# A change to a kernel

A Trainium2 kernel in raw Bass. Each change is traced through the code before it is run; then its result is given, and at the end why.

## The inputs

From the reference program:

~~~python
D_MODEL = 1024
BATCH = 1
SEQ = 256
DEPTH = 2
HEAD_DIM = 64
DIFF_W = (D_MODEL * 3 // 8)
DELTA_W = (D_MODEL * 3 // 8)
CONV_CH = D_MODEL - DIFF_W - DELTA_W
DIFF_HEADS = DIFF_W // HEAD_DIM
DIFF_DIM = HEAD_DIM // 2
DELTA_HEADS = DELTA_W // HEAD_DIM
CONV_WIDTH = 31
SHORT_CONV = 3
CHUNK = 64
Q_BLOCK = 128
D_FF = 4 * D_MODEL
IN_W = 2 * CONV_CH + 3 * DIFF_W + 4 * DELTA_W + 4 * DELTA_HEADS
NORM_EPS = 1e-6
GRID_W = 64
CTX_LEN = 256
N_MIXERS = 2
N_MLA_LAYERS = (DEPTH + N_MIXERS - 1) // N_MIXERS
N_POOL_LAYERS = DEPTH // N_MIXERS
MLA_HEADS = 8
QK_NOPE_DIM = 128
QK_ROPE_DIM = 64
V_HEAD_DIM = 128
Q_LORA_RANK = 384
KV_LORA_RANK = 256
MLA_IN_DIM = Q_LORA_RANK + KV_LORA_RANK + QK_ROPE_DIM
ROPE_THETA = 10000.0
POOL_WINDOWS = (2, 4, 8, 16)
N_POOL_GROUPS = 4
POOL_GROUP_DIM = D_MODEL // N_POOL_GROUPS
PEER_HEADS = 8
PEER_N_KEYS = 128
PEER_N_EXPERTS = PEER_N_KEYS * PEER_N_KEYS
PEER_QUERY_DIM = 256
PEER_HALF = PEER_QUERY_DIM // 2
PEER_TOPK = 16
def setup_inputs(seed=0):
    out = dict(first_inputs(seed))
    for name, value in second_inputs(seed + 1).items():
        if name != "x":
            out[name + "_2"] = value
    return out
def setup_inputs(seed=0):
    import zlib
    import numpy as np
    out = dict(_drawn_inputs(seed))
    spreads = {}
    factors = {'conv_ln_b': 4.242,
     'ctx_2': 8.0,
     'c_ctx_2': 6.676,
     'b_mod_2': 3.368,
     'mla_w_in_2': 2.962,
     'mla_q_norm_2': 8.0,
     'mla_kv_norm_2': 8.0,
     'mla_w_uq_2': 5.65,
     'mla_w_ukv_2': 2.893,
     'mla_w_o_2': 2.788,
     'pool_scale_2': 5.185}
    for name, (base, spread) in spreads.items():
        noise = np.random.default_rng([zlib.crc32(name.encode()), seed]).standard_normal(out[name].shape)
        drawn = base * np.exp(spread * noise) if base else spread * noise
        out[name] = jnp.asarray(drawn.astype(out[name].dtype))
    for name, factor in factors.items():
        out[name] = (out[name] * factor).astype(out[name].dtype)
    return out
~~~

## The kernel

This version passes the check below. Parts that the changes do not touch are left out, as marked.

~~~python
from contextlib import ExitStack
import math
import numpy as np
import concourse.bass as bass
from concourse import mybir
F32 = mybir.dt.float32
F32R = mybir.dt.float32r
U32 = mybir.dt.uint32
BF16 = mybir.dt.bfloat16
ALU = mybir.AluOpType
ACT = mybir.ActivationFunctionType
AX = mybir.AxisListType
P = 128
S = 256
TB = S // P
D = 1024
KT = D // P
DEPTH = 2
HD = 64
CONV_CH, CONV_W = 256, 31
PADC = CONV_W // 2
DH, NMAP, DD = 6, 12, 32
GH = 6
PAIRS = GH // 2
CHUNK = 64
MATS = 2 * GH * TB
GRP = 2 * TB
BLOCKS = GH * CHUNK
F_FF = 4096
RING = 4
SLOT = 2048
SPLIT = KT * S + 4 * D
BANK = 512
NBANK = 4
CTX = 256
MH, NOPE, ROPE, VD = 8, 128, 64, 128
QR, KVR = 384, 256
NK = 128
PH, TOPK = 8, 16
HH = 2 * PH
WINDOWS = (2, 4, 8, 16)
ALPHA = (2.0 * DEPTH) ** 0.25
NEG = -3.4e38
MIX_SLOTS, FF_SLOTS = 2 + 12 + 4, F_FF // P
Z_SLOTS, Z_BANK, BD = 12, 4, 24 + 384
LAYER_SLOTS = MIX_SLOTS + FF_SLOTS
# ... lines 47 to 53 stand in the diff
MOD_CHUNKS = 3
MOD_OPS = KT * (MOD_CHUNKS + 1)
MOD_COLS = 48 + 16
MOD_EARLY = 10
MOD_END = (KT * (MOD_CHUNKS + 1) + MOD_CHUNKS + 1, KT * (2 * MOD_CHUNKS + 1) + MOD_CHUNKS + 1)
class Stream:
    def __init__(self):
        self.base, self.before, self.prior = {}, {}, {}
        g, loads, last = 0, [0] * RING, [None] * RING
        order = []
        for _ in range(DEPTH):
            order += [("mix", MIX_SLOTS), ("ff", FF_SLOTS)]
        peer = lambda l: [(f"qk{l}", QK_SLOTS), (f"early{l}", HALF_SLOTS), (f"exp{l}", EXP_SLOTS), (f"late{l}", HALF_SLOTS)]
        order += [("mla", MLA_SLOTS)] + peer(0) + [("pool", POOL_SLOTS)] + peer(1)
        self.order = order
        seen = {}
        for seg, n in order:
            rep = seen.get(seg, 0)
            seen[seg] = rep + 1
            if rep == 0:
                self.base[seg], self.before[seg] = g, list(loads)
            if rep == 1:
                self.per_layer = [a - b for a, b in zip(loads, self.before[seg])] if seg == "mix" else self.per_layer
            for pos in range(n):
                r = self.ring(seg, pos)
                if pos < RING:
                    self.prior[(seg, rep, pos)] = last[r]
                last[r] = g
                loads[r] += 1
                g += 1
    def ring(self, seg, pos):
        return (pos + (seg[:5] == "early") + FF_RING * (seg == "ff")) % RING
    def loaded(self, seg, pos, lay=None):
        r = self.ring(seg, pos)
        n = 16 * (self.before[seg][r] + pos // RING + 1)
        return n if lay is None else lay * (16 * self.per_layer[r]) + n
    def used(self, seg, pos, lay=None):
        n = self.base[seg] + pos + 1
        return n if lay is None else lay * LAYER_SLOTS + n
STREAM = Stream()
class Jobs:
    def __init__(self, jobs):
        self.n = len(jobs)
        self.at, self.who, self.nth = {}, [], []
        total = {"act": 0, "dve": 0}
        for i, (key, who) in enumerate(jobs):
            assert key not in self.at, key
            self.at[key] = i
            total[who] += 1
            self.who.append(who)
            self.nth.append(total[who])
        self.total = total
    def sems(self, ctx, nc, name):
        self.filled = ctx.enter_context(nc.semaphore(f"{name}_bank_filled"))
        self.read = {w: ctx.enter_context(nc.semaphore(f"{name}_bank_read_{w}")) for w in ("act", "dve")}
        self.next = {"pe": 0, "act": 0, "dve": 0}
        return self
    def _at(self, it, per, n):
        return n if it is None else it * per + n
    def give(self, pe, key, it=None):
        i = self.at[key]
        assert i == self.next["pe"] % self.n, (key, i, self.next["pe"])
        self.next["pe"] += 1
        if i >= NBANK:
            w = self.who[i - NBANK]
            pe.wait_ge(self.read[w], self._at(it, self.total[w], self.nth[i - NBANK]))
        return i % NBANK
    def take(self, eng, who, key, it=None):
        i = self.at[key]
        assert self.who[i] == who and self.nth[i] - 1 == self.next[who] % self.total[who], (key, who)
        self.next[who] += 1
        eng.wait_ge(self.filled, self._at(it, self.n, i + 1))
        return i % NBANK
    def evac(self, eng, key, it=None):
        i = self.at[key]
        w = self.who[i]
        eng.wait_ge(self.read[w], self._at(it, self.total[w], self.nth[i]))
    def peek(self, eng, key, it=None):
        i = self.at[key]
        eng.wait_ge(self.filled, self._at(it, self.n, i + 1))
        return i % NBANK
# ... lines 135 to 138 left out
def layer_jobs():
# ... lines 140 to 166 left out
    j += [(("h2", i), "dve") for i in range(4)]
# ... lines 168 to 172 left out
    def at(self, n=None, it=None):
# ... lines 174 to 177 left out
    def __init__(self, eng, sem, per, it=None):
        self.eng, self.sem, self.per, self.it, self.n = eng, sem, per, it, 0
# ... lines 180 to 208 left out
COLUMNS = (-0.5, 1e-6, 1e-5, 1.0 / D, 1.0 / HD)
# ... lines 210 to 219 left out
def constants():
# ... lines 221 to 253 left out
    cols = np.tile(np.array([COLUMNS]), (P, 1))
# ... lines 255 to 257 left out
    out = [mats[m] for m in MATRICES[:3]] + [cols] + [mats[m] for m in MATRICES[3:]] + [in_chunk(m) for m in CHUNKED]
# ... lines 259 to 274 left out
def plan_memory(nc, ctx, k):
# ... lines 276 to 278 left out
    k.alias = lambda name, at, n: nc.alloc_sbuf_tensor_at(name, [P, n], F32R, offset=start + 4 * (RING * SLOT + at), align_bytes=4)
    k.psum = [ctx.enter_context(nc.psum_tensor(f"bank{i}", [P, BANK], F32)) for i in range(8)]
    a = Arena(k.sb)
    k.ring = [ring[:, i * SLOT:(i + 1) * SLOT] for i in range(RING)]
    ring_r = k.alias("ring_r", -RING * SLOT, RING * SLOT)
    k.ring_r = [ring_r[:, i * SLOT:(i + 1) * SLOT] for i in range(RING)]
    k.x = a.take(TB, D)
    k.hT_r = shaped(k.alias("hT_r", a.off, KT * S)[:, :], KT, S)
    k.hT = a.take(KT, S)
    k.stat = a.take(16)
    k.zero = a.take(64).bitcast(BF16)
    k.zero_row = a.take(256).bitcast(BF16)
    k.const = a.take(C_POOL)
    k.c = {m: k.const[:, i * P:(i + 1) * P] if i < 3 else k.const[:, C_LATE + (i - 3) * P:C_LATE + (i - 2) * P]
           for i, m in enumerate(MATRICES)}
    k.cc = {m: k.const[:, C_CHUNKED + i * CHUNK:C_CHUNKED + (i + 1) * CHUNK] for i, m in enumerate(CHUNKED)}
    k.head_sum = shaped(k.const[:, C_SUM:C_SPREAD], 6, 12)
    k.head_spread = k.const[0:12, C_SPREAD:C_SPREAD + 6 * P]
    k.dist = shaped(k.const[:, C_DIST:C_COS], TB, S)
    k.cos, k.sin = k.const[:, C_COS:C_SIN], k.const[:, C_SIN:C_POOL]
    k.minus_half, k.eps6, k.eps5, k.inv_d, k.inv_hd = (k.const[:, C_COL + i:C_COL + i + 1] for i in range(5))
    k.free = a.off
    k.late = k.free - (C_POOL - C_LATE)
    b = Arena(k.sb, k.free)
    b.take(8 * MATS * P)
    flat = [k.sb[:, k.free + i * MATS * P:k.free + (i + 1) * MATS * P] for i in range(8)]
    stack = lambda at: shaped(k.sb[:, k.free + at:k.free + at + MATS * CHUNK], MATS, CHUNK)
    k.D2 = stack(0)
    k.AT, _, k.DM, k.DT, k.EB, k.E, k.A, k.AQT = (stack(11008 + i * MATS * CHUNK) for i in range(8))
    k.LT, k.Y = k.DM, k.DT
    k.T, k.TT = k.EB, k.E
    k.prob = k.sb[:, k.free:k.free + NMAP * TB * S].rearrange("p (m q k) -> p m q k", m=NMAP, q=TB)
    k.ATd = [shaped(flat[2][:, i * 512:(i + 1) * 512], TB, S) for i in range(2)]
    k.qkd = shaped(flat[2][:, 1024:1024 + 1536], 6, S)
    at = lambda i, n: k.sb[:, k.free + i:k.free + i + n]
    k.od, k.dv, k.od2 = (shaped(at(8704 + i * 768, 768), TB, 384) for i in range(3))
    k.raw = shaped(at(11008, 9 * 258), 9, 258)
    k.sq = shaped(at(14080, 1536), 6, S)
    k.rn = at(20224, S)[0:12, :]
    k.post = [at(i * D, D) for i in range(2)]
    k.diag_r = shaped(at(18432, TB * P), TB, P)
    k.csig = shaped(at(23296, 512), 2, S)
    k.nwT = shaped(at(6144, 1536), 2, TB, PAIRS, P)
    k.junk = [at(20480 + i * 512, 512) for i in range(4)]
    k.tmp512 = [at(22528 + i * 512, 512) for i in range(4)]
    k.ff_at = k.free
    k.ff_hi = k.free + MATS * P
    k.cxc, k.crs = shaped(at(23808, 512), 2, S), at(24320, S)
    k.o2 = shaped(at(9216, 768), TB, 384)
    k.sT = b.take(9, S)
    k.zsT = b.take(3, S)
    k.Kn, k.Vn = b.take(TB, 384), b.take(TB, 384)
    k.o = k.Kn
    k.mix_h = [shaped(k.alias(f"mix_h{i}", b.off + i * KT * S, KT * S)[:, :], KT, S) for i in range(2)]
    k.kbg, k.kdec, k.vb = b.take(2, TB, 384), b.take(2, TB, 384), b.take(2, TB, 384)
    mix_w = [k.alias(f"mix_w{i}", k.free + i * SLOT, SLOT)[:, :] for i in range(4)]
    k.mix_high = {i: mix_w[n % 4] for n, i in enumerate(SPLIT_MIX)}
    k.st = b.take(2, PAIRS, P)
    scan = b.take(768)
    k.qse, k.v = at(3072, 384), at(3456, 384)
    k.cpad = shaped(scan[:, 0:2 * (S + 2 * PADC)], 2, S + 2 * PADC)
    k.cacc = b.take(2, S)
    k.csq = k.cacc
    k.ba = b.take(TB, 24)
    k.ga = b.take(TB, GH * 2)
    k.gb = b.take(TB, GH * 2)
    k.ge = b.take(TB, GH * 2)
    k.g = b.take(TB, GH * 2)
    k.beta = b.take(TB, GH * 2)
    k.gsum_c = b.take(TB, 24)
    k.eg = b.take(TB, GH * 2)
    k.ekd = b.take(TB, GH * 2)
    k.beg = b.take(TB, GH * 2)
    k.gl = b.take(4, 6)
    k.mx = b.take(NMAP, TB)
    k.ssum = b.take(NMAP, TB)
    k.rsum = b.take(NMAP, TB)
    k.negA = b.take(12)
    k.lam = b.take(8)
    k.lprod = b.take(2, 32)
    k.sub = b.take(1)
    k.onorm = b.take(12)
    k.mod_at = b.off - (MOD_CHUNKS + 1) * SLOT
    k.vec = b.take(VCOLS)
    k.row = b.take(RCOLS)
    k.cin = b.take(16 + 96)
# ... lines 365 to 370 stand in the diff
def group_cols(v, tb, dr, hp):
    return v[:, tb, dr * GH + hp:dr * GH + hp + 5:2]
class Release:
    def __init__(self, k):
        self.k, self.owed = k, 0
    def owe(self):
        self.owed += 1
    def pay(self, ins):
        if self.owed:
            ins.then_inc(self.k.weights_used, self.owed)
            self.owed = 0
def slot(k, pe, seg, pos, lay=None):
    r = STREAM.ring(seg, pos)
    pe.wait_ge(k.weights_loaded[r], STREAM.loaded(seg, pos, lay))
    return k.ring[r]
def pe_transpose_x(k, pe, J, key, lay, n, rel=None):
    banks = [J.give(pe, (key, i), lay) for i in range(4)]
    for tb in range(TB):
        pe.wait_ge(k.h_scaled.sem, k.h_scaled.at(n + tb + 1, lay))
        for i in range(4):
            for kk in range(2):
                t = pe.matmul(k.psum[banks[i]][:, kk * S + tb * P:kk * S + (tb + 1) * P],
                              k.x[:, tb, (2 * i + kk) * P:(2 * i + kk + 1) * P], k.diag_r[:, tb, :], start=True, stop=True)
                if rel is not None:
# ... lines 395 to 403 stand in the diff
        if rel is not None:
            rel.pay(m)
def mix_split(lay, i):
    return lay * MIX_SPLITS + SPLIT_MIX.index(i) + 2
def dve_mix_low(k, v, lay, i):
    r = STREAM.ring("mix", 2 + i)
    v.wait_ge(k.w_high_ready, mix_split(lay, i))
    v.tensor_tensor(k.ring_r[r], k.ring[r], k.mix_high[i].bitcast(F32), ALU.subtract).then_inc(k.w_low_ready, 1)
def act_mix_high(k, a, lay, i):
    r = STREAM.ring("mix", 2 + i)
    a.wait_ge(k.weights_loaded[r], STREAM.loaded("mix", 2 + i, lay))
    a.activation(k.mix_high[i], k.ring[r], ACT.Copy).then_inc(k.w_high_ready, 1)
def pe_layer(k, pe, lay):
    J, c, ps, rel = k.J1, k.c, k.psum, Release(k)
    wait = lambda sig, n=None: pe.wait_ge(sig.sem, sig.at(n, lay))
    pe_transpose_x(k, pe, J, "h", lay, 0)
    J.evac(pe, ("h", 2), lay)
    J.evac(pe, ("h", 3), lay)
    slots = []
    for tb in range(TB):
        b = J.give(pe, ("bd", tb), lay)
        for kt in range(KT):
            if len(slots) < 2 and kt % 4 == 0:
                slots.append(slot(k, pe, "mix", kt // 4, lay))
            m = pe.matmul(ps[b][:, 0:BD], k.hT[:, kt, tb * P:(tb + 1) * P], slots[kt // 4][:, (kt % 4) * BD:(kt % 4 + 1) * BD],
                          start=kt == 0, stop=kt == KT - 1)
            if tb == 1 and kt == 3:
                m.then_inc(k.weights_used, 1)
        m.then_inc(J.filled, 1)
    rel.owe()
    def project(i, key):
        if i in SPLIT_MIX:
            pe.wait_ge(k.w_low_ready, mix_split(lay, i))
            r = STREAM.ring("mix", 2 + i)
        else:
            w = slot(k, pe, "mix", 2 + i, lay)
        b = J.give(pe, key, lay)
        for half in range(1 if key == ("s", 4) else 2):
            for kt in range(KT):
                to, cols = ps[b][:, half * S:(half + 1) * S], slice(half * 1024 + kt * P, half * 1024 + (kt + 1) * P)
                if i in SPLIT_MIX:
                    m = pe_three(pe, to, (k.mix_high[i][:, cols], k.ring_r[r][:, cols]), (k.mix_h[0][:, kt, :], k.mix_h[1][:, kt, :]),
                                 kt == 0, kt == KT - 1)
                else:
                    m = pe.matmul(to, w[:, cols], k.hT[:, kt, :], start=kt == 0, stop=kt == KT - 1)
                if kt == 0:
                    rel.pay(m)
        m.then_inc(J.filled, 1)
        rel.owe()
    project(0, "cg")
    project(1, "ca")
    pe.wait_ge(k.const_loaded, 16)
    wait(k.g_ready)
    b = J.give(pe, "gc", lay)
    for tb in range(TB):
        rel.pay(pe.matmul(ps[b][:, tb * 24:tb * 24 + 6], c["tri_f"], k.g[:, tb, 0:6], start=True, stop=True))
        pe.matmul(ps[b][:, tb * 24 + 6:tb * 24 + 12], c["tri_b"], k.g[:, tb, 6:12], start=True, stop=True)
        m = pe.matmul(ps[b][:, tb * 24 + 12:tb * 24 + 24], c["same"], k.g[:, tb, :], start=True, stop=True)
    m.then_inc(J.filled, 1)
    b = J.give(pe, "gl", lay)
    for hp in range(2):
        for ch in range(4):
            tb, par = ch // 2, ch % 2
            cols = k.g[:, tb, :].rearrange("p (d a h) -> p d a h", d=2, h=2)[:, :, :, hp]
            m = pe.matmul(ps[b][hp * 64:hp * 64 + 64, ch * 6:ch * 6 + 6], c["same"][:, par * 64:par * 64 + 64], cols,
                          start=True, stop=True)
    m.then_inc(J.filled, 1)
    def decay_rows(g):
        dr, tb = groups()[g]
        b = J.give(pe, ("gr", g), lay)
        for h in range(GH):
            for par in range(2):
                rows = slice(par * 64, par * 64 + 64)
                m = pe.matmul(ps[b][rows, h * 64:h * 64 + 64], k.g[rows, tb, dr * GH + h:dr * GH + h + 1].to_broadcast([64, 64]),
                              c["tri_b" if dr else "tri_f"][rows, rows], start=True, stop=True)
        m.then_inc(J.filled, 1)
    for i in range(5):
        project(2 + i, ("s", i))
# ... lines 482 to 615 left out
            pe_transpose_heads(k, pe, J, "yd", k.od, lay)
    J.evac(pe, ("tyt", len(LEVELS) - 1, GRP - 1), lay)
    wait(k.kv_scaled)
    for dr in range(2):
        banks = [J.give(pe, ("w", dr, par), lay) for par in range(2)]
        for tb in range(TB):
            for p in range(PAIRS):
                for hp, par in ((0, 0), (1, 1), (1, 0), (0, 1)):
                    rows, h, at = slice(par * 64, par * 64 + 64), 2 * p + hp, tb * PAIRS + p
                    m = pe.matmul(ps[banks[par]][hp * 64:hp * 64 + 64, at * 64:at * 64 + 64],
                                  k.kbg[rows, dr, tb, h * HD:(h + 1) * HD], k.TT[rows, GH * groups().index((dr, tb)) + h, :],
                                  start=True, stop=True)
                    if (tb, p) == (TB - 1, PAIRS - 1) and hp != par:
                        m.then_inc(J.filled, 1)
    def out_kt(kt, tbs=range(TB)):
        w = slot(k, pe, "mix", 14 + kt // 2, lay)
        for tb in tbs:
            for half in range(2):
                d = kt % 2 * D + half * 512
                m = pe.matmul(ps[4 + 2 * tb + half][:, :], k.hT[:, kt, tb * P:(tb + 1) * P], w[:, d:d + 512],
                              start=kt == OUT_ORDER[0], stop=kt == OUT_ORDER[-1])
        return m
    J.evac(pe, ("yd", 1), lay)
    J.evac(pe, ("qk", 1), lay)
    for n in range(4):
        where = [(n // 2, n % 2), (1 - n // 2, 1 - n % 2)]
        if n == 0:
            J.evac(pe, ("w", 1, 1), lay)
            wait(k.state_zeroed)
        else:
            J.evac(pe, ("kv", n - 1, 1), lay)
        b = J.give(pe, ("v", n), lay)
        for dr, (tb, par) in enumerate(where):
            rows = slice(par * 64, par * 64 + 64)
            for h in range(GH):
                m = pe.matmul(ps[b][rows, h * HD:(h + 1) * HD], k.TT[rows, GH * groups().index((dr, tb)) + h, :],
                              k.vb[rows, dr, tb, h * HD:(h + 1) * HD], start=h == 0, stop=False, skip_group_check=True)
            if n:
                for p in range(PAIRS):
                    m = pe.matmul(ps[b][rows, p * P:(p + 1) * P], k.nwT[:, dr, tb, p, rows], k.st[:, dr, p, :],
                                  start=False, stop=False, skip_group_check=True)
        m.then_inc(J.filled, 1)
        if n:
            b = J.give(pe, ("qs", n), lay)
            for dr, (tb, par) in enumerate(where):
                rows = slice(par * 64, par * 64 + 64)
                for p in range(PAIRS):
                    m = pe.matmul(ps[b][rows, p * P:(p + 1) * P], k.sT[:, p, tb * P + par * 64:tb * P + par * 64 + 64],
                                  k.st[:, dr, p, :], start=True, stop=True)
            m.then_inc(J.filled, 1)
        J.evac(pe, ("v", n), lay)
        if n < 3:
            for dr, (tb, par) in enumerate(where):
                rows = slice(par * 64, par * 64 + 64)
                b = J.give(pe, ("kv", n, dr), lay)
                for p in range(PAIRS):
                    m = pe.matmul(ps[b][:, p * P:(p + 1) * P], k.kdec[rows, dr, tb, p * P:(p + 1) * P],
                                  k.v[rows, p * P:(p + 1) * P], start=True, stop=True)
                m.then_inc(J.filled, 1)
        b = J.give(pe, ("ao", n), lay)
        for dr, (tb, par) in enumerate(where):
            rows = slice(par * 64, par * 64 + 64)
            for h in range(GH):
                m = pe.matmul(ps[b][rows, h * HD:(h + 1) * HD], k.AQT[rows, GH * groups().index((dr, tb)) + h, :],
                              k.v[rows, h * HD:(h + 1) * HD], start=True, stop=True)
        m.then_inc(J.filled, 1)
        if n == 0:
            wait(k.z_read)
        if n < 3:
            out_kt(OUT_ORDER[n])
    wait(k.conv_out)
    out_kt(OUT_ORDER[3])
    out_kt(OUT_ORDER[4]).then_inc(k.weights_used, 2)
    wait(k.o_ready)
    pe_transpose_heads(k, pe, J, "yx", k.o, lay)
    J.evac(pe, ("yx", 1), lay)
    out_kt(OUT_ORDER[5]).then_inc(k.weights_used, 1)
    for tb in range(TB):
# ... lines 694 to 700 stand in the diff
        X = k.FF
        pe.wait_ge(X.u_split, X.base(lay) + 1)
        J.evac(pe, ("h2", [J.at[("h2", i)] % NBANK for i in range(4)].index(0)), lay)
        hi, lo = (lambda kt: X.uh[0][:, kt * P:(kt + 1) * P]), (lambda kt: X.ring_r[0][:, kt * P:(kt + 1) * P])
        for kt in range(KT):
            if kt % 2 == 0:
                wait(k.h_high, kt // 2 + 1)
            for w in (hi, lo):
                pe.matmul(ps[0][:, 0:S], w(kt), X.hh[:, kt, :], start=(kt, w) == (0, hi), stop=False)
        for kt in range(KT):
            if kt % 2 == 0:
                J.evac(pe, ("h2", kt // 2), lay)
            m = pe.matmul(ps[0][:, 0:S], hi(kt), k.hT_r[:, kt, :], start=False, stop=kt == KT - 1)
        m.then_inc(X.up, 1)
    pe_experts(k, pe, FF_SLOTS, k.FF, lay, k.y_ff, first_up, by_block=True)
    if lay == 0:
        pe_mod(k, pe, J, "mod", lay, 0, MOD_COLS)
        J.evac(pe, "mod", lay)
def pe_mod(k, pe, J, key, lay, c0, c1):
    pe.wait_ge(k.mod_added, MOD_END[lay])
    b = J.give(pe, key, lay if key == "mod" else None)
    for t in range(c0, c1):
        chunk, at = (1 + t // 16, t % 16) if t < 48 else (0, t - 48)
        m = pe.matmul(k.psum[b][:, t - c0:t - c0 + 64], k.mod_sum[:, chunk, at * P:(at + 1) * P], k.c["ones"][:, 0:64], start=True, stop=True)
    m.then_inc(J.filled, 1)
def pe_transpose_heads(k, pe, J, key, src, lay):
    for i in range(2):
        b = J.give(pe, (key, i), lay)
        for kk in range(2 if i == 0 else 1):
            for tb in range(TB):
                m = pe.transpose(k.psum[b][:, kk * S + tb * P:kk * S + (tb + 1) * P],
                                 src[:, tb, (2 * i + kk) * P:(2 * i + kk + 1) * P], k.c["ident"])
        m.then_inc(J.filled, 1)
def pe_experts(k, pe, n, X, lay, done, first, late=None, before_last=None, by_block=False):
    ps = k.psum
    base = X.base(lay)
    def up(u, j):
        pe.wait_ge(X.u_split, j)
        for kt in range(KT):
            hi, lo = X.uh[u % 2][:, kt * P:(kt + 1) * P], X.ring_r[u][:, kt * P:(kt + 1) * P]
            for i, (w, h) in enumerate(((hi, X.hh), (hi, k.hT_r), (lo, X.hh))):
                m = pe.matmul(ps[u][:, 0:S], w, h[:, kt, :], start=(kt, i) == (0, 0), stop=(kt, i) == (KT - 1, 2))
        m.then_inc(X.up, 1)
    def down(u, j, last=False):
        pe.wait_ge(X.v_split, j)
        pe.wait_ge(X.weighted, j)
        for tb in range(TB):
            t = slice(tb * P, (tb + 1) * P)
            for half in range(2):
                d = slice(half * 512, (half + 1) * 512)
                hi, lo = X.vh[u % 2][:, d], X.ring_r[u][:, D + half * 512:D + (half + 1) * 512]
                for g, w in ((X.gh[u % 2], hi), (X.gh[u % 2], lo), (X.gl[u % 2], hi)):
                    m = pe.matmul(ps[4 + 2 * tb + half][:, :], g[:, t], w, start=False, stop=False, skip_group_check=True)
            if last and tb < TB - 1:
                m.then_inc(done.sem, 1)
        m.then_inc(k.weights_used, 1)
    first()
    with pe.Fori(0, n // 4 - 1) as i:
        for u in range(4):
            up((u + 1) % 4, base + i * 4 + (u + 2))
            down(u, base + i * 4 + (u + 1))
    for u in range(4):
        if u < 3:
            up(u + 1, base + (n - 4 + u + 2))
        down(u, base + (n - 4 + u + 1), by_block and u == 3)
    for t in range(0 if late is None else EARLY):
        r, half, j = t // 2 % RING, t % 2, late * EARLY + t + 1
        if t == EARLY - 1:
            before_last()
        pe.wait_ge(k.late_split, j)
        pe.wait_ge(k.late_weighted, j)
        for tb in range(TB):
            rows = slice(tb * P, (tb + 1) * P)
            for d in range(2):
                hi = X.late_vh[t % 4][:, d * 512:(d + 1) * 512]
                lo = k.ring_r[r][:, half * D + d * 512:half * D + (d + 1) * 512]
                for g, w in ((X.gh[t % 2], hi), (X.gh[t % 2], lo), (X.gl[t % 2], hi)):
# ... lines 778 to 785 left out
def dve_evac_h(k, v, J, key, col, lay):
    for i in (1, 3):
        b = J.take(v, "dve", (key, i), lay)
        for kk in range(2):
            kt = 2 * i + kk
            m = v.tensor_scalar(k.hT[:, kt, :], k.psum[b][:, kk * S:(kk + 1) * S], k.vec[:, col + kt:col + kt + 1], None, ALU.mult)
        m.then_inc(J.read["dve"], 1)
def dve_post(k, v, st, lay, which, acc, done):
    v.wait_ge(k.post_loaded, lay * 32 + 32)
    half_of = lambda t, half: t[:, half * 512:(half + 1) * 512]
    def weighted(tb):
        v.wait_ge(acc.sem, acc.at(tb + 1, lay))
        second = (which, tb) == (0, 1)
        for half in (0, 1) if second else (1, 0):
            if half == 0 or second:
                v.wait_ge(k.y_squares.sem, k.y_squares.at(4 * which + 2 * tb + half + 1, lay))
            v.tensor_tensor(k.tmp512[2 * tb + half], k.psum[4 + 2 * tb + half][:, :], half_of(k.post[which], half), ALU.mult)\
             .then_inc(k.y_weighted.sem, 1)
    def added(tb):
# ... lines 805 to 809 left out
    if which == 0:
        for tb in range(TB):
            weighted(tb)
            added(tb)
    else:
        for step in (weighted, added):
# ... lines 816 to 828 left out
def dve_experts(k, v, seg, n, X, lay, factor, static=False, squared=False, aside=None):
# ... lines 830 to 902 left out
def dve_layer(k, v, sd, lay):
    J, c, ps = k.J1, k.c, k.psum
# ... lines 905 to 1033 left out
        for at, t, n in spans:
# ... lines 1035 to 1155 left out
    for i in range(4):
        wait(k.h_high, i + 1)
        b = J.take(v, "dve", ("h2", i), lay)
# ... lines 1159 to 1185 left out
def act_squares_x(k, a, lay, n, parts, done=None, at=None):
# ... lines 1187 to 1192 left out
def act_evac_h(k, a, J, key, col, lay):
    for i in (0, 2):
        b = J.take(a, "act", (key, i), lay)
        for kk in range(2):
            kt = 2 * i + kk
            m = a.activation(k.hT[:, kt, :], k.psum[b][:, kk * S:(kk + 1) * S], ACT.Copy, scale=k.vec[:, col + kt:col + kt + 1])
        m.then_inc(J.read["act"], 1)
def act_y_squares(k, a, lay, which, tb, acc):
    a.wait_ge(acc.sem, acc.at(tb + 1, lay))
    for half in range(2):
# ... lines 1203 to 1205 left out
        a.activation(k.junk[i], k.psum[4 + i][:, :], ACT.Square, scale=D ** -0.5,
                     accum_out=k.stat[:, 2 + i:3 + i]).then_inc(k.y_squares.sem, 1)
def act_evac_mod(k, a, J, key, lay, c0, c1):
    b = J.take(a, "act", key, lay if key == "mod" else None)
    a.activation(k.mod_raw[:, lay, c0:c1], k.psum[b][:, 0:c1 - c0], ACT.Copy).then_inc(J.read["act"], 1)
def act_layer(k, a, lay):
    J, ps = k.J1, k.psum
# ... lines 1213 to 1341 left out
    for i in range(4):
        b = J.peek(a, ("h2", i), lay)
# ... lines 1344 to 1363 left out
def act_experts(k, a, seg, n, X, lay, func, static=False, squared=False):
# ... lines 1365 to 1368 left out
    def tile(i, u, last=False):
        j = base + i * 4 + (u + 1)
        a.wait_ge(X.up, j)
        a.activation(X.r[u % 2], k.psum[u][:, 0:S], func).then_inc(X.acted, 1)
# ... lines 1373 to 1392 left out
    J, c = k.J1, k.c
# ... lines 1394 to 1439 left out
    def used(pos, lay, seg="mix"):
# ... lines 1441 to 1446 left out
    for lay in range(DEPTH):
# ... lines 1448 to 1529 left out
def plan_memory2(k):
# ... lines 1531 to 1560 left out
    high = lambda name, at, n: k.alias(name, at, n)[:, :]
# ... lines 1562 to 1590 left out
    high = lambda name, at, n: k.alias(name, at, n)[:, :]
# ... lines 1592 to 1594 left out
    assert n.off + KT * S + 2 * SLOT <= k.block1_end - DEPTH * MOD_COLS
# ... lines 1596 to 1602 left out
def pe_transpose(k, pe, J, key, src, it=None, ready=None, at=None, warm=False):
    banks = [J.give(pe, (key, i), it) for i in range(4)]
    for tb in range(TB):
        if warm and tb:
            pe_warm(k, pe, SCORE_BANK, WARM_BLOCK[1])
        if ready is not None:
            pe.wait_ge(ready.sem, at(tb))
        for i in range(4):
            for kk in range(2):
                t = pe.transpose(k.psum[banks[i]][:, kk * S + tb * P:kk * S + (tb + 1) * P],
# ... lines 1613 to 1615 left out
def pe_row(k, pe, J, sig, it=None):
    pe.wait_ge(k.diag_ready.sem, sig)
    for i in range(2):
        b = J.give(pe, (("g", i)), it)
        pe.matmul(k.psum[b][:, :], k.c["ones"], k.diag[:, 4 * i:4 * i + 4, :], start=True, stop=True).then_inc(J.filled, 1)
def pe_out(k, pe, seg, pos0, src):
    for s in range(4):
        w = slot(k, pe, seg, pos0 + s)
        for tb in range(TB):
            for kk in range(2):
                kt = 2 * s + kk
                for half in range(2):
                    m = pe.matmul(k.psum[4 + 2 * tb + half][:, :], src[:, kt, tb * P:(tb + 1) * P],
# ... lines 1629 to 1632 left out
    pe.matmul(k.psum[0][:, 0:64], k.zero[:, :], k.zero_row[:, 0:64], start=True, stop=True).then_inc(k.y2_acc.sem, 1)
# ... lines 1634 to 1638 left out
def pe_out_three(k, pe, seg, pos0, src, w_high, done):
    for s in range(4):
        w = k.ring_r[STREAM.ring(seg, pos0 + s)]
        pe.wait_ge(k.w_low_ready, MLA_FIRST + done + s + 1)
        for tb in range(TB):
            for kk in range(2):
                kt = 2 * s + kk
                for half in range(2):
                    cols = slice(kk * D + half * 512, kk * D + (half + 1) * 512)
                    m = pe_three(pe, k.psum[4 + 2 * tb + half][:, :], [t[:, tb * P:(tb + 1) * P] for t in src(kt)],
                                 (w_high[pos0 + s][:, cols], w[:, cols]), kt == 0, kt == KT - 1)
# ... lines 1650 to 1652 left out
    pe.matmul(k.psum[0][:, 0:64], k.zero[:, :], k.zero_row[:, 0:64], start=True, stop=True).then_inc(k.y2_acc.sem, 1)
def pe_mla(k, pe):
    J, c, ps = k.J2, k.c, k.psum
# ... lines 1656 to 1714 left out
    for h in range(MH):
        b = J.give(pe, ("uk", h))
        for kt in range(2):
            cols = slice(h * 256 + kt * P, h * 256 + (kt + 1) * P)
            m = pe_three(pe, ps[b][:, :], (hi[:, cols], lo[:, cols]), (k.kv_high[:, kt, :], k.kv_low[:, kt, :]), kt == 0, kt == 1)
# ... lines 1720 to 1723 left out
    for i in range(8):
        tok, half = slice(i // 2 * P, (i // 2 + 1) * P), i % 2
        b = J.give(pe, ("uv", i))
        for kt in range(2):
            cols = slice(kt * D + half * 512, kt * D + (half + 1) * 512)
            m = pe_three(pe, ps[b][:, :], (k.kv_high[:, kt, tok], k.kv_low[:, kt, tok]), (hi[:, cols], lo[:, cols]), kt == 0, kt == 1)
# ... lines 1730 to 1774 left out
def pe_peer(k, pe, l):
    J, c, ps = k.J3, k.c, k.psum
    if l:
        pe_warm(k, pe, (k.J4.at[("g", 1)] + 1) % NBANK, WARM_BLOCK[0])
# ... lines 1779 to 1842 left out
    for g in range(W_GROUPS):
        if g == J.at[("eu", EARLY_SELECT - 1)] % NBANK:
# ... lines 1845 to 1884 left out
def pe_pool(k, pe):
    J, ps = k.J4, k.psum
    pe_warm(k, pe, (k.J3.at[("g", 1)] + 1) % NBANK, WARM_BLOCK[0])
# ... lines 1888 to 1922 left out
def mod_evac(k, eng, J, who, key, dst, shift, scale, it=None):
    for i in range(4):
# ... lines 1925 to 1927 left out
        for kk in range(2):
            kt = 2 * i + kk
            src = k.psum[b][:, kk * S:(kk + 1) * S]
# ... lines 1931 to 1938 left out
def dve_post_norm(k, v, sd, J, n, acc, at, it=None):
# ... lines 1940 to 1944 left out
    for tb in range(TB):
        v.wait_ge(acc.sem, acc.at(at + tb + 1))
        for half in range(2):
            t = k.ptmp[half]
            xs = k.x[:, tb, half * 512:(half + 1) * 512]
            sd.link(v.tensor_tensor(t, k.psum[4 + 2 * tb + half][:, :], k.gbc[:, half * 512:(half + 1) * 512], ALU.mult))
# ... lines 1951 to 1969 left out
def dve_affine_scale(k, v, sd, J, n, it=None):
# ... lines 1971 to 1979 left out
def dve_h_columns(k, v, sd, ns, done):
    cols = ((0, SC2, SH2), (1, SC1, SH1), (1, SC2, SH2))
    for n in ns:
        l, scale, shift = cols[n]
# ... lines 1984 to 2004 left out
def dve_mla(k, v, sd):
    J, ps = k.J2, k.psum
# ... lines 2007 to 2112 left out
        for at, rows, n in ((0, slice(0, FULL_ROWS), TOPK), (FULL, slice(FULL_ROWS, TOPK), PART_COLS)):
# ... lines 2114 to 2156 left out
    J = k.J3
# ... lines 2158 to 2215 left out
def dve_pool(k, v, sd):
    J = k.J4
# ... lines 2218 to 2238 left out
    for g in (1, 3):
        b = J.take(v, "dve", ("gp", g))
        for dt in range(2):
            m = v.tensor_scalar(k.hT[:, 2 * g + dt, :], k.psum[b][:, dt * S:(dt + 1) * S],
# ... lines 2243 to 2245 left out
def act_gate_row(k, a, J, n, it=None):
    for i in range(2):
        a.dma_start((k.lng, k.lnb)[i], k.dram["ln"][n:n + 1, i * D:(i + 1) * D].to_broadcast([P, D])).then_inc(k.ln_loaded, 16)
    for i in range(2):
        b = J.take(a, "act", ("g", i), it)
        a.activation(k.gbc[:, i * 512:(i + 1) * 512], k.psum[b][:, :], ACT.Copy).then_inc(J.read["act"], 1)
def act_keys(k, a, l):
    a.dma_start(k.keys, k.dram["w2"][KEY_SLOTS[l]]).then_inc(k.keys_loaded, 16)
def act_mla(k, a, sa):
    J, ps = k.J2, k.psum
# ... lines 2256 to 2308 left out
def act_peer(k, a, sa, l):
    J = k.J3
# ... lines 2311 to 2313 left out
    def query(h):
        b = J.take(a, "act", ("q", h), l)
        a.activation(k.qT[:, 2 * h:2 * h + 2, :], shaped(k.psum[b][:, :], 2, S), ACT.Copy).then_inc(J.read["act"], 1)
    def score(h):
        b = J.take(a, "act", ("s", h), l)
        a.activation(k.s[:, :, 2 * h:2 * h + 2, :], shaped(k.psum[b][:, :], TB, 2, NK), ACT.Copy).then_inc(J.read["act"], 1)
# ... lines 2320 to 2323 left out
    def early_up(t):
        b = J.take(a, "act", ("eu", t), l)
        a.activation(k.early[:, t, :], k.psum[b][:, 0:S], ACT.Gelu).then_inc(J.read["act"], 1)
# ... lines 2327 to 2348 left out
    for i, (arr, n) in enumerate(((0, 2), (2, 1))):
        b = J.take(a, "act", ("rt", i), l)
        a.activation(k.rT[:, arr:arr + n, :], shaped(k.psum[b][:, 0:n * S], n, S), ACT.Copy).then_inc(J.read["act"], 1)
# ... lines 2352 to 2354 left out
    for g in range(W_GROUPS):
# ... lines 2356 to 2358 left out
        a.activation(k.W[:, 4 * g:4 * g + 4, :], shaped(k.psum[g % 4][:, :], 4, P), ACT.Copy).then_inc(k.w_read, 1)
        e = g // 4
        if g % 4 == 3:
# ... lines 2362 to 2365 left out
            a.activation(k.early2[i], k.psum[4 + e % 4][:, 0:S], ACT.Gelu).then_inc(k.up_read, 1)
# ... lines 2367 to 2379 left out
def act_pool(k, a, sa):
    J = k.J4
# ... lines 2382 to 2387 left out
    for i in range(4):
        b = J.take(a, "act", ("z", i))
        a.activation(k.zp[:, 2 * i:2 * i + 2, 8:8 + S], shaped(k.psum[b][:, :], 2, S), ACT.Copy).then_inc(J.read["act"], 1)
    for g in (0, 2):
        b = J.take(a, "act", ("gp", g))
        for dt in range(2):
            m = a.activation(k.hT[:, 2 * g + dt, :], k.psum[b][:, dt * S:(dt + 1) * S], ACT.Copy,
# ... lines 2395 to 2439 left out
class Pass:
    def __init__(self, k, ctx, nc, name, n, at, hi, shift=0):
# ... lines 2442 to 2446 left out
        hidden = k.alias(f"{name}_hidden", at, 4 * S)
        self.gh, self.gl = ([hidden[:, (2 * j + i) * S:(2 * j + i + 1) * S] for i in range(2)] for j in range(2))
        high = k.alias(f"{name}_high", hi, SPLIT)
        self.hh = shaped(high[:, 0:KT * S], KT, S)
        flat = k.sb[:, hi:hi + SPLIT]
        self.back = [flat[:, KT * S + s * 512:KT * S + (s + 1) * 512] for s in range(RING)]
# ... lines 2453 to 2458 left out
def build(nc, dram, out, upto=9):
    with ExitStack() as ctx:
# ... lines 2461 to 2514 left out
        k.diag_ready = sig("diag_ready", 4)
        k.y2_acc = sig("y2_acc", 4)
        k.x2_done = sig("x2_done", 8)
        k.ln_var = sig("ln_var", 8)
        k.ln_rstd = sig("ln_rstd", 8)
        k.y_exp = sig("y_exp", 4)
        k.sel_ready = sig("sel_ready", 2)
        k.gate2_arg = sig("gate2_arg", 2)
        k.gate2_exp = sig("gate2_exp", 2)
        k.c_ready = sem("c_ready")
        k.mod_ready = sem("mod_ready")
        k.h_columns = sem("h_columns")
        k.mla_loaded = sem("mla_loaded")
        k.z_squares = sem("z_squares")
        k.cq_ready = sem("cq_ready")
        k.ckv_ready = sem("ckv_ready")
        k.rope_ready = sem("rope_ready")
        k.s_max = sem("s_max")
        k.s_filled = sem("s_filled")
        k.s_read = sem("s_read")
        k.p_ready = sem("p_ready")
        k.hot_ready = sem("hot_ready")
        k.w_filled = sem("w_filled")
        k.w_read = sem("w_read")
        k.early_out = sem("early_out")
        k.early2_out = [sem(f"early2_out{i}") for i in range(4)]
        k.hh_ready = sem("hh_ready")
        k.w_high_ready, k.w_low_ready = sem("w_high_ready"), sem("w_low_ready")
        k.up_filled, k.up_read = sem("up_filled"), sem("up_read")
        k.early_back = [sem(f"early_back{r}") for r in range(RING)]
        k.late_g, k.late_g_high, k.late_weighted = sem("late_g"), sem("late_g_high"), sem("late_weighted")
        k.late_v_high, k.late_split, k.late_down = sem("late_v_high"), sem("late_split"), sem("late_down")
        k.spill = nc.dram_tensor("spill", (SELECT_GROUPS + BUILD_GROUPS, P, 4 * S), F32, kind="Internal").ap()
        k.pooled_ready = sem("pooled_ready")
        k.ln_loaded = sem("ln_loaded")
        k.keys_loaded = sem("keys_loaded")
        k.zp_cleared = sem("zp_cleared")
        k.dve2_step = sem("dve2_step")
        k.pool2_step = sem("pool2_step")
        k.dve_step = sem("dve_step")
        k.act_step = sem("act_step")
        k.pool_step = sem("pool_step")
        k.weights_used = sem("weights_used")
        k.params_loaded = sem("params_loaded")
        k.post_loaded = sem("post_loaded")
        k.start_loaded = sem("start_loaded")
        k.const_loaded = sem("const_loaded")
        k.zeroed = sem("zeroed")
        k.stored = sem("stored")
        k.counts_loaded = sem("counts_loaded")
        k.mod_added = sem("mod_added")
        k.mod_loaded = [sem(f"mod_loaded{c}") for c in range(MOD_CHUNKS)]
        k.ctx_loaded = sem("ctx_loaded")
        k.c_loaded = sem("c_loaded")
        k.sums_zeroed = sig("sums_zeroed", 1)
        k.weights_loaded = [sem(f"weights_loaded{r}") for r in range(RING)]
        k.J1 = Jobs(layer_jobs()).sems(ctx, nc, "layer")
        k.J2 = Jobs(mla_jobs()).sems(ctx, nc, "mla")
        k.J3 = Jobs(peer_jobs()).sems(ctx, nc, "peer")
        k.J4 = Jobs(pool_jobs()).sems(ctx, nc, "pool")
        k.PX = Pass(k, ctx, nc, "peer_pass", EXP_SLOTS, k.exp_at, k.late)
        k.FF = Pass(k, ctx, nc, "ff", FF_SLOTS, k.ff_at, k.ff_hi, FF_RING)
        block = ctx.enter_context(nc.Block())
        @block.sync
        def _(sp):
            sp.dma_start(k.x[:, :, :], dram["x"].rearrange("(t p) d -> p t d", p=P)).then_inc(k.start_loaded, 16)
            sp.dma_start(k.const[:, 0:C_LATE], dram["const"][:, 0:C_LATE]).then_inc(k.start_loaded, 16)
            sp_layers(k, sp)
            if upto > 1:
                sp_second(k, sp, upto)
            if upto == 1:
                sp.wait_ge(k.x_done.sem, k.x_done.at(None, 1))
            else:
                sp.wait_ge(k.x2_done.sem, 7 if upto > 4 else 2 * (upto - 1))
            for tb in range(TB):
                if upto > 4 and tb:
                    sp.wait_ge(k.x2_done.sem, 8)
                sp.dma_start(out[tb * P:(tb + 1) * P, :], k.x[:, tb, :]).then_inc(k.stored, 16)
# ... lines 2593 to 2599 stand in the diff
                pe_layer(k, pe, lay)
            if upto > 1:
                pe_mla(k, pe)
            if upto > 2:
                pe_peer(k, pe, 0)
            if upto > 3:
                pe_pool(k, pe)
            if upto > 4:
                pe_peer(k, pe, 1)
        @block.vector
# ... lines 2610 to 2615 stand in the diff
            for lay in range(DEPTH):
                dve_layer(k, v, sd, lay)
            if upto > 1:
                dve_mla(k, v, sd)
            if upto > 2:
                dve_peer(k, v, sd, 0)
            if upto > 3:
                dve_pool(k, v, sd)
            if upto > 4:
                dve_peer(k, v, sd, 1)
        @block.scalar
        def _(a):
            a.dma_start(k.cin[:, :], dram["c_in"]).then_inc(k.c_loaded, 16)
            for lay in range(DEPTH):
                act_layer(k, a, lay)
            if upto > 1:
                act_mla(k, a, None)
            if upto > 2:
                act_peer(k, a, None, 0)
            if upto > 3:
                act_pool(k, a, None)
            if upto > 4:
                act_peer(k, a, None, 1)
        @block.gpsimd
        def _(p):
            p.wait_ge(k.start_loaded, 32)
            for lay in range(DEPTH):
                pool_layer(k, p, lay)
            st2 = Steps(p, k.pool2_step, 0)
            for n in range(min(upto, 5) - 1):
                pool_ln_rstd(k, p, st2, n)
def tiles_t(w):
    kk, m = w.shape
    return w.reshape(kk // P, P, m // P, P).transpose(2, 1, 0, 3).reshape(m // P, P, kk)
def in_slots(parts):
    out, row, used = [], [], 0
    for a in parts:
        if used + a.shape[1] > SLOT:
            out.append(row)
            row, used = [], 0
        row.append(a)
        used += a.shape[1]
    out.append(row)
    full = np.zeros((len(out), P, SLOT), np.float32)
    for i, r in enumerate(out):
        c = 0
        for a in r:
            full[i, :, c:c + a.shape[1]] = a
            c += a.shape[1]
    return full
def natural(w):
    kk, n = w.shape
    t = w.reshape(kk // P, P, n)
    return [np.concatenate([t[2 * s], t[2 * s + 1]], 1) for s in range(kk // P // 2)]
def layer_slots(i, l):
    w = i["w_in"][l]
    o = np.cumsum([0, 512, 384, 384, 384, 1152, 384, 24])
    conv, dq, dk, dv, gq, gz, ba = (w[:, o[j]:o[j + 1]] for j in range(7))
    nat = in_slots(natural(np.concatenate([ba, dv], 1)))
    t = tiles_t(np.concatenate([gq, conv, dq, dk, gz], 1))
    pairs = [(11, 12), (9, 10), (0, 1), (2, 3), (4, 5), (6, 7), (8,), (13, 14), (15, 16), (17, 18), (19, 20), (21,)]
    tr = [np.concatenate([t[j] for j in p] + ([np.zeros_like(t[0])] if len(p) == 1 else []), 1) for p in pairs]
    wo = in_slots(natural(i["w_out"][l]))
    ff = np.concatenate([tiles_t(i["w_ff1"][l]), i["w_ff2"][l].reshape(FF_SLOTS, P, D)], 2)
    return [nat, np.stack(tr), wo, ff]
def cols(v):
    return v.reshape(-1, P).T
def lay_out(i):
    f = lambda a: np.asarray(a)
    i = {n: f(a) for n, a in i.items()}
    w1 = []
    vec, row, post = [], [], []
    for l in range(DEPTH):
        w1 += layer_slots(i, l)
        tap = i["conv_dw_w"][l].reshape(CONV_W, 2, P).transpose(2, 1, 0).reshape(P, 2 * CONV_W)
        dt = i["delta_conv_w"][l].reshape(3, 9, P).transpose(2, 1, 0).reshape(P, 27)
        two = lambda a: np.concatenate([a, a])[:, None]
        vec.append(np.concatenate([cols(i["pre_mix_w"][l]), cols(i["pre_mlp_w"][l]), tap, cols(i["conv_dw_b"][l]),
                                   cols(i["conv_ln_w"][l]), cols(i["conv_ln_b"][l]), two(i["diff_subln_w"][l]),
# ... lines 2695 to 2723 left out
    c_in = np.concatenate([cols(i["c_2"][0]), cols(i["c_ctx_2"])] + [cols(i["b_mod_2"][l]) for l in range(DEPTH)], 1)
    first3 = lambda a: [cols(a.reshape(2 * DEPTH, D)[n]) for n in range(3)]
    vec2 = np.concatenate([cols(i["mla_q_norm_2"][0]), cols(i["mla_kv_norm_2"][0]),
                          cols(i["pool_scale_2"][0])] + first3(i["ln_g_2"]) + first3(i["ln_b_2"]), 1)
# ... lines 2728 to 2743 left out
~~~

## The check

Each version is built for the chip and then run in the instruction-level simulator with its race detector on. The run must end, and the outputs must be finite and agree with the reference within bounds. A version can fail by a data race, a semaphore race, a deadlock, NaN or inf, wrong values, a read of memory that it has not written, or a refusal by the build. The simulator fills memory that was never written with NaN and refuses most reads of bytes that still belong to an earlier tile.

## Change 1, to the kernel above

~~~diff
--- before.py
+++ after.py
@@ -47,7 +47,7 @@
 FF_RING = MIX_SLOTS % RING
 MLA_SLOTS, QK_SLOTS, EXPERTS, POOL_SLOTS = 12, 8, 128, 9
 EARLY_SELECT, EARLY_BUILD = 20, 16
-WARM_BEGIN, WARM_MIX, WARM_BLOCK = 24, 21, (26, 11)
+WARM_BEGIN, WARM_BLOCK = 24, (26, 11)
 EARLY = EARLY_SELECT + EARLY_BUILD
 EXP_SLOTS, HALF_SLOTS = EXPERTS - EARLY, EARLY // 2
 SELECT_GROUPS, BUILD_GROUPS = EARLY_SELECT // 4, EARLY_BUILD // 4
@@ -365,6 +365,7 @@
     k.cs = b.take(16)
     k.mod_raw = b.take(DEPTH, MOD_COLS)
     k.block1_end = b.off
+    k.zeros_r = k.alias("zeros_r", k.block1_end, 456)
     k.mod_in = [k.sb[:, k.ff_hi + SPLIT + i * SLOT:k.ff_hi + SPLIT + (i + 1) * SLOT] for i in range(MOD_CHUNKS)]
     k.mod_sum = shaped(k.sb[:, k.mod_at:k.mod_at + (MOD_CHUNKS + 1) * SLOT], MOD_CHUNKS + 1, SLOT)
     k.ctx = shaped(k.sb[:, k.mod_at - TB * D:k.mod_at], TB, D)
@@ -395,9 +396,15 @@
                     rel.pay(t)
             if tb == TB - 1:
                 t.then_inc(J.filled, 1)
-def pe_warm(k, pe, bank, n):
+def pe_warm(k, pe, bank, n, forms=()):
     for _ in range(n):
         pe.matmul(k.psum[bank][:, :], k.zero[:, :], k.zero_row[:, :], start=True, stop=True)
+    for times, weights, moving, cols, added in forms:
+        for i in range(times):
+            pe.matmul(k.psum[bank][:, 0:cols], k.zeros_r[:, weights:weights + P], k.zeros_r[:, moving:moving + cols],
+                      start=i == 0 or not added, stop=i == times - 1 or not added)
+MIX_FORMS = (((8, 0, 128, 320, False), (8, 0, 129, 320, False), (8, 0, 128, 320, True), (8, 0, 129, 320, True)),
+             ((8, 0, 128, 256, False), (8, 0, 129, 256, False), (8, 1, 132, 256, True), (8, 1, 133, 256, True), (8, 0, 130, 320, True)))
 def pe_clear(k, pe, rel=None):
     for b in range(4):
         m = pe.matmul(k.psum[4 + b][:, :], k.zero[:, :], k.zero_row[:, :], start=True, stop=False, skip_group_check=True)
@@ -694,7 +701,7 @@
         out_kt(OUT_ORDER[6], (tb,))
         out_kt(OUT_ORDER[7], (tb,)).then_inc(k.y_acc.sem, 1)
     rel.owe()
-    pe_warm(k, pe, J.at[("h2", 0)] % NBANK, WARM_MIX)
+    pe_warm(k, pe, J.at[("h2", 0)] % NBANK, 0, MIX_FORMS[lay])
     pe_transpose_x(k, pe, J, "h2", lay, 2, rel)
     pe_clear(k, pe)
     def first_up():
@@ -2593,7 +2600,7 @@
             sp.wait_ge(k.stored, 32)
         @block.tensor
         def _(pe):
-            pe.wait_ge(k.zeroed, 2)
+            pe.wait_ge(k.zeroed, 3)
             pe_warm(k, pe, 0, WARM_BEGIN)
             pe.wait_ge(k.start_loaded, 32)
             for lay in range(DEPTH):
@@ -2610,6 +2617,7 @@
         def _(v):
             v.memset(k.zero[:, :], 0.0).then_inc(k.zeroed, 1)
             v.memset(k.zero_row[:, :], 0.0).then_inc(k.zeroed, 1)
+            v.memset(k.zeros_r[:, :], 0.0).then_inc(k.zeroed, 1)
             v.memset(k.mod_raw[:, :, :], 0.0).then_inc(k.mod_added, MOD_CHUNKS + 1)
             v.wait_ge(k.start_loaded, 32)
             sd = Steps(v, k.dve2_step, 0)
~~~

### Trace

1. The diff, in order.
   - Constants: `WARM_MIX` is removed; `WARM_BEGIN` and `WARM_BLOCK` keep their values.
   - `plan_memory`: a new F32R alias `k.zeros_r`, 456 columns, at `k.block1_end`.
   - `pe_warm`: a new argument `forms`, which adds F32R matmuls from `k.zeros_r` into `k.psum[bank][:, 0:cols]`; a new table `MIX_FORMS` with two rows.
   - `pe_layer`: 21 bf16 warm matmuls become 0 plus `MIX_FORMS[lay]`, in the same bank.
   - Tensor block: the wait on `k.zeroed` goes from 2 to 3.
   - Vector block: one more memset, with a third increment of `k.zeroed`.

2. Removed name. Does anything still read `WARM_MIX`? Its printed use was `pe_warm(k, pe, J.at[("h2", 0)] % NBANK, WARM_MIX)`, which the diff replaces. The other printed callers pass `WARM_BEGIN`, `WARM_BLOCK[0]` and `WARM_BLOCK[1]`. They pass no `forms`, so the default `()` makes the new loop empty for them. Closed.

3. Index ranges in `zeros_r`. Weights start at 0 or 1 and take 128 columns, ending at 128 or 129. Moving ranges are 128 to 448, 129 to 449, 128 to 384, 129 to 385, 132 to 388, 133 to 389 and 130 to 450. The largest end is 450, under 456. Weights at 1 end at column 129 and their moving ranges start at 132 or 133. Overlap would only be two reads anyway.

4. Alignment and operands. Columns 1, 129 and 133 are odd, so their byte offsets are odd multiples of 4. The Trainium skill requires a start at a multiple of the element size, which is 4 bytes for this data, so odd columns are legal. Both operands are F32R, from one tensor, and the output is an F32 bank. Stationary width is 128, moving width is 320 or 256, output at most 320 fp32 = 1280 bytes of a 2048-byte bank. F32R operands already go through `pe.matmul` with `k.ring_r` and `k.mix_high`, under the same kind of alias. Closed on shape.

5. Who writes these bytes, and under which name? `v.memset(k.zeros_r[:, :], 0.0)` writes all 456 columns on all 128 partitions through the F32R handle itself, so the writer's dtype matches what the matmul reads. VectorE can write SBUF, and zero has the same representation in either form. The Trainium skill does not say that a memset refuses this dtype. A builder rule on it remains a residual risk that no printed line settles.

6. Ordering of that write. DVE issues memsets of `zero`, `zero_row` and `zeros_r`, each with `.then_inc(k.zeroed, 1)`, giving 1, 2, 3. PE waits for 3 before `pe_warm(k, pe, 0, WARM_BEGIN)`, and `pe_layer` comes after. The total of exactly 3 can be reached only when all three have completed, so the wait covers the two old tensors as well as the new one. Would a left at 2 anywhere else matter? The only printed wait is the changed one. Closed.

7. Neighbours on DVE. The next instruction is the memset of `k.mod_raw`, which adds `MOD_CHUNKS + 1` = 4 to `k.mod_added`. `mod_raw` spans `DEPTH * MOD_COLS` = 128 columns and ends at `b.off`, which is `block1_end`. `zeros_r` starts there, so the two are adjacent and disjoint. `k.start_loaded` and the rest keep their counts.

8. Do other tenants write `[block1_end, block1_end + 456)` while the zeros are needed? The alias formula is `start + 4 * (RING * SLOT + at)`, the same as for `hT_r` at `a.off`, so `at` is an arena column. The printed block 1 views lie lower: `mod_in` ends at `ff_hi + 6144 + 6144`, inside the 24576 columns from `free`; `mod_sum` ends at `mod_at + 8192`, which is `b.off` before `vec`. The second plan asserts `n.off + KT * S + 2 * SLOT <= k.block1_end - DEPTH * MOD_COLS`. Its use, if any, of later bytes would come after the two layers, and `MIX_FORMS` is read only in `pe_layer`. So the zeros hold from start to the layer 1 trip on the printed lines.

9. Space. The new view takes 456 * 4 = 1824 bytes per partition. The printed takes are 2048 + 2048 + 16 + 64 + 256 before the constants, then 24576 for the matrices and about 12000 more, plus 8192 for the ring. That is about 49200 columns, but `C_POOL`, `VCOLS`, `RCOLS` and the size of `k.sb` stand in left-out lines. The 208 KiB usable figure is 53248 columns, so the margin is modest and the total cannot be formed. This stays an open risk, not a finding.

10. The bank before the warm matmuls. Could bank `J.at[("h2", 0)] % NBANK` still be in a reader's hands? The `give` comes later, inside `pe_transpose_x`, so the waits must come earlier. The printed tail gives `v`, `qs`, `ao` for n = 3, then `yx` 0 and 1, then `h2`. If no left-out job intervenes, the fourth job before `h2` 0 is `("qs", 3)`, whose reading feeds the output that `wait(k.o_ready)` covers; then `J.evac(pe, ("yx", 1), lay)` follows. The old call wrote all 512 columns of that bank at that point; the new writes touch 320 or fewer there, with no added bank. The set of accesses is a subset of the old one in place and position.

11. Accumulation flags. For layer 0, forms 1 and 2 set start and stop on all 8. Forms 3 and 4 set start at i = 0 only, neither at i = 4, and stop at i = 7. For layer 1, forms 3 to 5 accumulate likewise, each group opened and closed before the next. By the Trainium skill, each first matmul clears the bits of its whole bank, so no later matmul adds onto stale data in columns 0 to 319 or 0 to 255. Other open groups: `out_kt` uses banks 4 to 7, while the warm bank is below `NBANK` = 4, so no zero region is shared.

12. What follows. `pe_transpose_x` writes the bank in 128-column pieces with `start=True, stop=True`, replacing whatever the zeros left. The two `out_kt(OUT_ORDER[7], (tb,))` increments and `rel.owe()` are untouched; the warm matmuls carry no increments, so `weights_used`, `J.filled` and `y_acc` keep their counts. `MIX_FORMS[lay]` uses a Python integer from `range(DEPTH)`, and the table has two rows. No deadlock path appears.

13. Weighing. The riskiest new access is the F32R read of `zeros_r` by PE; it is closed by the third memset and `pe.wait_ge(k.zeroed, 3)`. What remains is room past `block1_end` and a build rule on the F32R memset, neither shown to fail. The forecast is a pass, with a build refusal as the likeliest alternative.

Verdict before the run: it passes the check (chance of passing: 75 in 100).

### Result

The version was refused by the build.

~~~text
AssertionError: memset: ap has dtype dt.float32r, which MEMSET cannot write (the compiler back end fails NEFF generation with NCC_IXCG864, an ISA check); memset a float32 bitcast of the access pattern instead, ap.bitcast(dt.float32), which fills it with the constant's float32 bits (a float32r matmul truncates the low 12 mantissa bits of whatever the tile holds)
  line 2749, in kernel: build(nc, dram, out)
  line 2616, in build: @block.vector
  line 2620, in _: v.memset(k.zeros_r[:, :], 0.0).then_inc(k.zeroed, 1)
~~~

## Trying a fix

The message says that MEMSET cannot write an access pattern of dtype float32r, and its last frame is `v.memset(k.zeros_r[:, :], 0.0).then_inc(k.zeroed, 1)` in the vector block. `k.zeros_r` comes from `k.alias`, which allocates its tensor as `F32R`, so the memset that the change added has an output the instruction refuses. Step 5 of the trace took the F32R handle as a merit and left the builder's rule as a residual risk. The neighbouring memsets write `k.zero` and `k.zero_row`, both bitcast to `BF16`, and `k.mod_raw`, taken from the arena; none of these is refused before or after. A repair can clear the same 456 columns through a float32 pattern, while the matmuls keep their F32R operands. A bitcast at the memset does that, as `k.mix_high[i].bitcast(F32)` already does for a read; retyping the alias would change the matmuls.

~~~diff
--- before.py
+++ after.py
@@ -2618,5 +2618,5 @@
             v.memset(k.zero[:, :], 0.0).then_inc(k.zeroed, 1)
             v.memset(k.zero_row[:, :], 0.0).then_inc(k.zeroed, 1)
-            v.memset(k.zeros_r[:, :], 0.0).then_inc(k.zeroed, 1)
+            v.memset(k.zeros_r[:, :].bitcast(F32), 0.0).then_inc(k.zeroed, 1)
             v.memset(k.mod_raw[:, :, :], 0.0).then_inc(k.mod_added, MOD_CHUNKS + 1)
             v.wait_ge(k.start_loaded, 32)
~~~

The bitcast keeps the address, the 456 columns and the third increment of `k.zeroed`, so the memset becomes legal and PE's wait for 3 still covers it. Zero has the same bits in both types. A second fault may have been hidden: a rule on F32R matmuls at odd columns, a check that wants F32R operands written as F32R, or bytes past `block1_end` used by a left-out line. Space was already allocated before the refusal. A pass is likelier than not. Chance of passing: 77 in 100.

The patched version passed the check.

The run confirms that the bitcast memset is accepted and that the forms, odd columns included, pass the build and the simulator; the patched version was not run on a chip. The rule on F32R matmuls, the check on their writer and the use of bytes past `block1_end`, which the forecast feared, did not show. The patch cures the fault and gives up nothing: the zeros, `MIX_FORMS` and the third increment remain. No other printed memset needs mending.

## Why change 1 failed

The deciding rule comes from the message, which attributes it to an ISA check in the compiler back end: MEMSET may not write a float32r access pattern, whatever the value. Before the change, no printed memset wrote a tensor made by `k.alias`, so none met the rule. The truncation of low mantissa bits that the message mentions does no harm here, since zero has none set and the matmul operands remain zero.

On a chip. The build refuses this version, so no program exists and nothing reaches a chip.

The trace in hindsight. Step 5 went wrong. It counted as a merit `so the writer's dtype matches what the matmul reads`, and that match is what the build refuses. It took it that an engine able to write SBUF may do so under this dtype with this opcode, and left the rule as `a residual risk`.

The printed code shows F32R inside `k.alias` and no cast in the new memset, so the dtype was plain to see. The F32R write by `tensor_tensor` in `dve_mix_low` is a different opcode and settles nothing for MEMSET. Whether MEMSET takes F32R needed the builder's rule itself, known from the message.

Step 13 ranked this refusal among the two remaining risks but forecast a pass. The room past `block1_end`, the other risk, gave no fault in the patched version.

Step 4, on the matmul operands, holds: `@block.tensor` stands before `@block.vector`, so the builder had already traced these matmuls when it refused the memset, and the patched version passes with the odd starts 1, 129 and 133. Step 3 also holds: the largest end is 450, within the 456 columns. The failing version was never simulated.

To carry over. When a change adds a memset, check the dtype of the destination access pattern itself, also where a helper such as `k.alias` sets it, since the builder refuses MEMSET to float32r even when the value is zero and the later matmul wants that dtype. A float32 bitcast of the pattern is accepted.
